# A change to a kernel

A Trainium2 kernel in Tile. Each change is traced through the code before it is run; then its result is given, and at the end why.

## The inputs

From the reference program:

~~~python
D_MODEL = 1024
BATCH = 1
SEQ = 512
DEPTH = 2
GRID_W = 64
CTX_LEN = 256
HEAD_DIM = 64
ATTN_DIM = D_MODEL // 2
N_Q_HEADS = ATTN_DIM // HEAD_DIM
N_KV_HEADS = N_Q_HEADS // 4
Q_PER_KV = N_Q_HEADS // N_KV_HEADS
KV_DIM = N_KV_HEADS * HEAD_DIM
GMLP_DIM = D_MODEL - ATTN_DIM
GMLP_GROUP_DIM = 128
N_GMLP_GROUPS = GMLP_DIM // GMLP_GROUP_DIM
CHUNK = 128
MIX_DIM = ATTN_DIM + GMLP_DIM
IN_DIM = ATTN_DIM + 2 * KV_DIM + 2 * GMLP_DIM
FF_DIM = 4 * D_MODEL
Q_BLOCK = 128
ROPE_THETA = 10000.0
EPS = 1e-6
N_MOD = 6
kernel_name = "hybrid_gmlp_gqa_prefix_dit"
_drawn_inputs = setup_inputs
def setup_inputs(seed: int = 0) -> dict:
    key = jax.random.key(seed)
    ks = jax.random.split(key, 17)
    f32 = jnp.float32
    nrm = lambda k, shape, s: (jax.random.normal(k, shape, f32) * s)
    gain = lambda k, shape: 1.0 + 0.02 * jax.random.normal(k, shape, f32)
    return {
        "x": nrm(ks[0], (BATCH, SEQ, D_MODEL), 1.0),
        "c": nrm(ks[1], (BATCH, D_MODEL), 1.0),
        "ctx": nrm(ks[2], (BATCH, CTX_LEN, D_MODEL), 1.0),
        "c_ctx": nrm(ks[3], (D_MODEL,), 1.0),
        "w_mod": nrm(ks[4], (DEPTH, D_MODEL, N_MOD * D_MODEL), D_MODEL ** -0.5),
        "b_mod": nrm(ks[5], (DEPTH, N_MOD * D_MODEL), 0.02),
        "norm1_g": gain(ks[6], (DEPTH, D_MODEL)),
        "w_in": nrm(ks[7], (DEPTH, D_MODEL, IN_DIM), D_MODEL ** -0.5),
        "q_norm_g": gain(ks[8], (DEPTH, HEAD_DIM)),
        "k_norm_g": gain(ks[9], (DEPTH, HEAD_DIM)),
        "gmlp_norm_g": gain(ks[10], (DEPTH, GMLP_DIM)),
        "w_spatial": nrm(ks[11], (DEPTH, N_GMLP_GROUPS, CHUNK, CHUNK), CHUNK ** -0.5),
        "b_spatial": gain(ks[12], (DEPTH, N_GMLP_GROUPS, CHUNK)),
        "w_out": nrm(ks[13], (DEPTH, MIX_DIM, D_MODEL), MIX_DIM ** -0.5),
        "norm2_g": gain(ks[14], (DEPTH, D_MODEL)),
        "w_ff1": nrm(ks[15], (DEPTH, D_MODEL, FF_DIM), D_MODEL ** -0.5),
        "w_ff2": nrm(ks[16], (DEPTH, FF_DIM, D_MODEL), FF_DIM ** -0.5),
    }
def setup_inputs(seed=0):
    import zlib
    import numpy as np
    out = dict(_drawn_inputs(seed))
    spreads = {}
    factors = {'ctx': 3.367,
     'norm1_g': 4.145,
     'q_norm_g': 8.0,
     'k_norm_g': 8.0,
     'gmlp_norm_g': 7.095,
     'b_spatial': 7.271,
     'norm2_g': 2.863}
    for name, (base, spread) in spreads.items():
        noise = np.random.default_rng([zlib.crc32(name.encode()), seed]).standard_normal(out[name].shape)
        drawn = base * np.exp(spread * noise) if base else spread * noise
        out[name] = __import__('jax').numpy.asarray(drawn.astype(out[name].dtype))
    for name, factor in factors.items():
        out[name] = (out[name] * factor).astype(out[name].dtype)
    return out
~~~

## The kernel

This version passes the check below. Parts that the changes do not touch are left out, as marked.

~~~python
from contextlib import ExitStack, nullcontext
import numpy as np
import concourse.bass as bass
import concourse.tile as tile
from concourse import mybir
from concourse._compat import with_exitstack
F32 = mybir.dt.float32
F32R = mybir.dt.float32r
I32 = mybir.dt.int32
AF = mybir.ActivationFunctionType
ALU = mybir.AluOpType
AX = mybir.AxisListType
D = 1024
KT = 8
SEQ = 512
CTX = 256
T = SEQ + CTX
DEPTH = 2
HD = 64
EPS = 1e-6
GELU_A = 0.044715
GELU_S = GELU_A * float(np.sqrt(2.0 / np.pi))
PK1 = {"c": (0, 8), "cc": (8, 16), "bmod": (16, 112), "ng": (112, 144), "gn": (144, 152), "ident": (152, 280), "sel": (280, 312)}
PK2 = {"qg": (0, 64), "kg": (64, 128), "bs": (128, 640)}
LATE = (3, None)
PAR = {"KF": 1, "XO": 1, "MS": 3, "KB": 6, "S0": 200.0, "S2": 1.0, "BK": 1, "CS": 0, "S1": 2400.0, "NS": 2, "CX": 0,
# ... lines 27 to 32 left out
def once(fn):
    left = [fn]
    return lambda: left.pop()() if left else None
class Flow:
    def __init__(self):
        self.vt = 0.0
        self.todo = []
        self.n = 0
        self.fillers = []
        self.busy = False
    def defer(self, delay, fn):
        self.n += 1
        self.todo.append((self.vt + delay, self.n, fn))
        self.todo.sort(key=lambda e: e[:2])
    def tick(self, ns=0.0):
        self.vt += ns
        if self.busy:
            return
        self.busy = True
        while self.todo and self.todo[0][0] <= self.vt:
            self.todo.pop(0)[2]()
        self.busy = False
# ... lines 55 to 67 left out
    def fill0(self, until):
        while self.vt < until:
            self.vt = max(self.vt, min([until] + [e[0] for e in self.todo]))
            self.tick()
    def step(self):
        while self.fillers:
            try:
                if next(self.fillers[0]) != "wait":
                    break
                return
            except StopIteration:
                self.fillers.pop(0)
        self.tick()
    def drain(self):
        while self.todo:
            self.fill(self.todo[0][0] + 1e-6)
    def run_fillers(self):
        while self.fillers:
            self.fill(self.vt + 1.0)
FILL0 = "mmoooooooomomom.mom.mom.mom.mo.oo"
EARLY = [f"A{i}" for i in range(7, 3, -1)] + [f"B{i}" for i in range(7)] + ["C0", "C1"] + [f"A{i}" for i in range(7, 3, -1)]
PLAN = (("w0", "w1", "x0", "kv", "A0", "u2", "A1", "A2", "x1", "B0", "B1", "B2"),
# ... lines 90 to 131 left out
def trunk(ctx: ExitStack, tc: tile.TileContext, xT, pk1, pk2, rope, wsT, w_mod, w_tok, w_u, w_out, w_ff1, w_ff2, outT):
    nc = tc.nc
    vec, act, pe, pool_e = nc.vector, nc.scalar, nc.tensor, nc.gpsimd
    fl = Flow()
    const = ctx.enter_context(tc.tile_pool(name="const", bufs=1))
    units = ctx.enter_context(tc.tile_pool(name="units", bufs=1))
    ring = ctx.enter_context(tc.tile_pool(name="ring", bufs=1))
    tmp = ctx.enter_context(tc.tile_pool(name="tmp", bufs=1))
    psum = ctx.enter_context(tc.tile_pool(name="psum", bufs=1, space=bass.MemoryType.PSUM))
    seq = [0]
    def nm(s):
        seq[0] += 1
        return f"{s}_{seq[0]}"
    def unit(tag, shape, dt=F32R):
        return units.tile(shape, dt, tag=tag, name=nm(tag))
    def tw(shape, dt=F32):
        return tmp.tile(shape, dt, tag="w", name=nm("w"), bufs=3)
    def tsm(shape, dt=F32):
        return tmp.tile(shape, dt, tag="s", name=nm("s"), bufs=3)
    def tk(shape, dt=F32R):
        return tmp.tile(shape, dt, tag="k", name=nm("k"), bufs=1)
    def small(n, dt=F32, tag="m", bufs=9):
        return tmp.tile([128, n], dt, tag=tag, name=nm(tag), bufs=bufs)
    def pa():
        return psum.tile([128, 1024], F32, tag="a", name=nm("pa"), bufs=2)
    def pb(shape=(128, 512)):
        return psum.tile(list(shape), F32, tag="b", name=nm("pb"), bufs=2)
    def pt(shape=(128, 512)):
        return psum.tile(list(shape), F32, tag="t", name=nm("pt"), bufs=2)
    def mm(out, a, b, start, stop, n):
        pe.matmul(out, a, b, start=start, stop=stop)
        fl.vt += max(n / 2.4, 113.0) + 3.0
    def split(hi, lo, src, eng=None):
        act.copy(hi, src)
        (eng or vec).tensor_tensor(out=lo, in0=src, in1=hi.bitcast(F32), op=ALU.subtract)
# ... lines 167 to 170 left out
    RING = 4
    held = []
    def convert():
        if held:
            split(*held.pop(0))
    def pump():
        while state["live"] < RING and state["pos"] < len(order):
# ... lines 178 to 189 left out
            elif key[0] == "mod":
                two = [ring.tile([128, 1024], F32, tag=t, name=nm(t), bufs=RING) for t in ("hi", "lo")]
# ... lines 192 to 197 left out
            else:
                raw = ring.tile([128, 1024], F32, tag="raw", name=nm("raw"), bufs=2)
# ... lines 200 to 204 left out
            hi = ring.tile([128, 1024], F32R, tag="hi", name=nm("hi"), bufs=RING)
            lo = ring.tile([128, 1024], F32R, tag="lo", name=nm("lo"), bufs=RING)
# ... lines 207 to 213 left out
    def settle():
        state["live"] -= state["freed"]
        state["freed"] = 0
        pump()
    def take(*key):
        if not ready:
            settle()
        k, hi, lo = ready.pop(0)
        assert k == key, (k, key)
        return hi, lo
    def release(n=1):
        state["freed"] += n
        fl.defer(PAR["REL"], settle)
# ... lines 227 to 235 left out
        vec.tensor_tensor(out=t, in0=y, in1=y, op=ALU.mult)
        vec.scalar_tensor_tensor(out=t, in0=t, scalar=-0.703952253, in1=v, op0=ALU.mult, op1=ALU.mult)
        vec.scalar_tensor_tensor(out=y, in0=t, scalar=1.681914091, in1=y, op0=ALU.add, op1=ALU.mult)
        vec.tensor_tensor(out=t, in0=y, in1=y, op=ALU.mult)
        vec.tensor_tensor(out=r, in0=t, in1=v, op=ALU.mult)
        vec.tensor_scalar(t, r, 0.375, -1.25, op0=ALU.mult, op1=ALU.add)
        vec.tensor_tensor(out=t, in0=t, in1=r, op=ALU.mult)
        vec.scalar_tensor_tensor(out=y, in0=t, scalar=1.875, in1=y, op0=ALU.add, op1=ALU.mult)
        return y
    c1 = const.tile([128, 312], F32, name="c1")
# ... lines 246 to 248 left out
    ones = const.tile([128, 128], F32, name="ones")
    pool_e.memset(ones, 1.0)
    mhalf = const.tile([128, 8], F32, name="mhalf")
    pool_e.memset(mhalf, -0.5)
    X = [unit(f"X{i}", [128, 2, T], F32) for i in range(4)]
# ... lines 254 to 256 left out
    sc = const.tile([128, 8, 2], F32, name="silu")
    cin = c1[:, 0:16].rearrange("p (c k) -> p k c", c=2)
    act.activation(sc, cin, AF.Tanh, scale=0.5)
    vec.scalar_tensor_tensor(out=sc, in0=sc, scalar=1.0, in1=cin, op0=ALU.add, op1=ALU.mult)
    vec.tensor_scalar_mul(sc, sc, 0.5)
    S32 = const.tile([128, 8, 32], F32, name="S32")
    vec.tensor_copy(S32.rearrange("p k (r c) -> p k r c", c=2), sc.unsqueeze(2).broadcast_to([128, 8, 16, 2]))
    modT = [const.tile([128, 48, 2], F32, name=f"modT{l}") for l in range(DEPTH)]
    Amod = [[const.tile([128, 8, 2], F32, name=f"A{l}{w}") for w in range(2)] for l in range(DEPTH)]
    def mod_chunk(l, j, lag=1200.0):
        ps = pb()
        ns = PAR["NS"] if j < 4 else 4
        rows = ns * 32
        for kb in range(0, 4, ns // 2):
            ws_ = take("mod", l, j, kb)[:ns // 2]
            for k2 in range(ns):
                k = kb * 2 + k2
                q = k2 * 32
                pe.matmul(ps[q:q + 32, :], S32[:, k, :], ws_[k2 // 2][:, k2 % 2 * 512:(k2 % 2 + 1) * 512], start=k < ns, stop=k >= KT - ns)
            fl.vt += PAR["MV"] * ns
            if j > 3:
                release()
            if kb < 4 - ns // 2:
                yield
        tr = (tw if l == 0 and j < 4 else tsm)([128, 512])
        vec.transpose(tr[0:rows], ps[0:rows])
        def fin():
            p4 = pt((128, 4, 2))
            for a in range(4):
                pe.matmul(p4[a * 32:a * 32 + 32], P1("sel")[0:rows], tr[0:rows].rearrange("p (m a i) -> p a m i", m=4, a=4)[:, a, :, 0:2], start=True, stop=True)
            mod_store(l, j, p4)
        if lag:
            fl.defer(lag, fin)
        else:
            fin()
        yield
    def mod_wide(l):
        raw = tk([128, 2, 512], F32)
        def load(i):
            j, k = divmod(i, KT)
            if j < 12:
                (nc.gpsimd if PAR["MQ"] else nc.sync).dma_start(raw[:, k % 2, :], w_mod[l, j, k // 2][:, (k % 2) * 512:(k % 2) * 512 + 512])
        load(0)
        for j in range(12):
            conds = range(2 if j < 4 else 1)
            acc = unit("C1", [128, 2, 512], F32)
            for k in range(KT):
                w = raw[:, k % 2, :]
                load(j * KT + k + 1)
                for cond in conds:
                    a, s = acc[:, cond, :], sc[:, k, cond:cond + 1]
                    if cond in PAR["MP"]:
                        if k == 0:
                            act.activation(a, w, AF.Copy, scale=s)
                        else:
                            p = tsm([128, 512])
                            act.activation(p, w, AF.Copy, scale=s)
                            pool_e.tensor_tensor(out=a, in0=a, in1=p, op=ALU.add)
                    elif k == 0:
                        vec.tensor_scalar_mul(a, w, s)
                    else:
                        vec.scalar_tensor_tensor(out=a, in0=w, scalar=s, in1=a, op0=ALU.mult, op1=ALU.add)
                if k not in PAR["YK"]:
                    yield
            nc_ = len(conds)
            part = small(32).rearrange("p (c b) -> p c b", c=2)
            for cond in conds:
                tr = tsm([128, 512])
                vec.transpose(tr, acc[:, cond, :])
                vec.tensor_reduce(out=part[:, cond, :], in_=tr.rearrange("p (b i) -> p b i", i=32), axis=AX.X, op=ALU.add)
                if cond in PAR["YC"]:
                    yield
            p4 = pt((128, 2, 4))
            for a in range(4):
                pe.matmul(p4[a * 32:a * 32 + 32, 0:nc_], P1("sel"), part.rearrange("p c (m a) -> p c m a", a=4)[:, 0:nc_, :, a], start=True, stop=True)
            mod_store(l, j, p4[:, 0:nc_].rearrange("p b a -> p a b"), nc_)
            if nc_ == 1:
                yield
    def mod_store(l, j, src, nc_=2):
        b0 = PK1["bmod"][0] + l * 48 + j * 4
        vec.tensor_tensor(out=modT[l][:, j * 4:j * 4 + 4, 0:nc_], in0=src, in1=c1[:, b0:b0 + 4].unsqueeze(2).broadcast_to([128, 4, nc_]), op=ALU.add)
        if j // 2 in (1, 4):
            w, k0 = (0 if j // 2 == 1 else 1), (j % 2) * 4
            g0 = PK1["ng"][0] + (l * 2 + w) * 8 + k0
            vec.scalar_tensor_tensor(out=Amod[l][w][:, k0:k0 + 4, 0:nc_], in0=modT[l][:, j * 4:j * 4 + 4, 0:nc_], scalar=1.0,
                                     in1=c1[:, g0:g0 + 4].unsqueeze(2).broadcast_to([128, 4, nc_]), op0=ALU.add, op1=ALU.mult)
    cx = kv0 = None
    ET = mybir.EngineType
    EN = {"D": ET.DVE, "P": ET.PE, "A": ET.Activation, "G": ET.Pool}
    def region(name):
        e = PAR["RM"].get(name, "")
        return tc.manual_schedule(engines={EN[c] for c in e}) if e else nullcontext()
    def run(gen):
        for _ in gen:
            fl.tick()
    class Norm:
        def __init__(self, l, w, off, n, cond):
            self.l, self.w, self.off, self.n, self.cond = l, w, off, n, cond
            self.acc = None
            self.tagn = 1 << (2 * l + w)
        def step(self, k):
            off, n = self.off, self.n
            if k == 0:
                tg = "acc0" if off == 0 else "acc1"
                self.acc = tmp.tile([128, n], F32, tag=tg, name=nm(tg), bufs=1)
                act.activation(self.acc, xk(0)[:, off:off + n], AF.Square)
                return
            sq = (tw if self is cx and PAR['SQ'] else tsm)([128, n])
            act.activation(sq, xk(k)[:, off:off + n], AF.Square)
            eng = pool_e if k < 7 and PAR["NP"] & self.tagn or self is cx else vec
            eng.tensor_tensor(out=self.acc, in0=self.acc, in1=sq, op=ALU.add)
        def sums(self, *others):
            every = (self,) + others
            ps = pt()
            o = 0
            for a in every:
                for t in range(a.n // 128):
                    pe.matmul(ps[:, o:o + 1], a.acc[:, t * 128:(t + 1) * 128], ones[:, 0:1], start=True, stop=True)
                    o += 1
            v = small(o)
            vec.tensor_scalar(v, ps[:, 0:o], 1.0 / D, EPS, op0=ALU.mult, op1=ALU.add)
            r = rsqrt(v, o, self.l)
            o = 0
            for a in every:
                a.diag(r[:, o:o + a.n // 128])
                o += a.n // 128
        def diag(self, r):
            nt = self.n // 128
            self.dg = tw([128, nt, 128])
            vec.tensor_copy(self.dg, r.unsqueeze(2).broadcast_to([128, nt, 128]))
        def bcast(self):
            self.bc = pt()
            for t in range(self.n // 128):
                pe.transpose(self.bc[:, t * 128:t * 128 + 128], self.dg[:, t, :], ident)
        def apply(self, h, ks=range(KT), between=None):
            l, w, off, n, cond = self.l, self.w, self.off, self.n, self.cond
            B = lambda k: modT[l][:, w * 24 + k, cond:cond + 1]
            def low(k, t):
                (pool_e if k % 2 < PAR['LP'].get('%d%d%d' % (l, w, off // 256), 0) else vec).scalar_tensor_tensor(out=h[k][:, 1, off:off + n], in0=t, scalar=B(k), in1=h[k][:, 0, off:off + n].bitcast(F32), op0=ALU.add, op1=ALU.subtract)
            last = None
            for k in ks:
                t = tsm([128, n])
                vec.scalar_tensor_tensor(out=t, in0=xk(k)[:, off:off + n], scalar=Amod[l][w][:, k, cond:cond + 1], in1=self.bc[:, 0:n], op0=ALU.mult, op1=ALU.mult)
                act.activation(h[k][:, 0, off:off + n], t, AF.Identity, bias=B(k))
                if last:
                    low(*last)
                last = (k, t)
                if between:
                    between(k)
            low(*last)
        def finish_later(self, h, d1=None):
            def one():
                self.sums()
                fl.defer(d1 or PAR["N1%d%d" % (self.l, self.w)], two)
            def two():
                self.bcast()
                self.apply(h)
            fl.defer(PAR["N0%d%d" % (self.l, self.w)], one)
    class TokProj:
        def __init__(self, l, grp, h, npair, sink):
            self.h, self.npair, self.sink, self.left = h, npair, sink, npair
            self.key = ("tok", l, grp)
            self.wb = {}
            self.early = PAR["BK"] == 1 and kv0 is None
        def passes(self, k):
            if k // 4 not in self.wb:
                self.wb[k // 4] = take(*self.key, k // 4)
            hi, lo = self.wb[k // 4]
            c = slice((k % 4) * 256, (k % 4 + 1) * 256)
            hk = self.h[k]
            return lambda ts: ((hk[:, 0, ts], hi[:, c]), (hk[:, 0, ts], lo[:, c]), (hk[:, 1, ts], hi[:, c]))
        def bank(self, tp):
            ps = (pt if self.early else pb)((128, 2, 256))
            self.left -= 1
            for t in range(2):
                ts = slice((tp * 2 + t) * 128, (tp * 2 + t + 1) * 128)
                for k in range(KT):
                    for i, (a, b) in enumerate(self.passes(k)(ts)):
                        mm(ps[:, t, :], a, b, k == 0 and i == 0, k == KT - 1 and i == 2, 256)
                    if k % 4 == 3:
                        if self.left == 0 and t == 1:
                            release()
                        fl.tick()
            self.sink(tp, ps)
            fl.tick()
        def wide(self, ks=range(KT)):
            if 0 in ks:
                self.left -= 2
                self.ps = [pa().rearrange("p (t n) -> p t n", t=2) for _ in range(2)]
            for k in ks:
                for t in range(4):
                    ts = slice(t * 128, t * 128 + 128)
                    for i, (a, b) in enumerate(self.passes(k)(ts)):
                        mm(self.ps[t // 2][:, t % 2, 0:256], a, b, k == 0 and i == 0, k == KT - 1 and i == 2, 256)
                fl.tick()
            if KT - 1 in ks:
                for tp in range(2):
                    self.sink(tp, self.ps[tp][:, :, 0:256])
    DENSE = {0: ((0, 384), (384, 384)), 1: ((0, 512),)}
    def fm_mms(dst, pairs, off, n):
        tot, i = 3 * len(pairs), 0
        for whi, wlo, rhi, rlo in pairs:
            for a, b in ((whi, rhi), (whi, rlo), (wlo, rhi)):
                mm(dst, a, b[:, off:off + n], i == 0, i == tot - 1, n)
                i += 1
    def w8(wb, R):
        whi, wlo = wb
        return [(whi[:, k * 128:k * 128 + 128], wlo[:, k * 128:k * 128 + 128], R[k][:, 0, :], R[k][:, 1, :]) for k in range(KT)]
    def w4(wb, m, R):
        whi, wlo = wb
        o = (m % 2) * 128
        return [(whi[:, k * 256 + o:k * 256 + o + 128], wlo[:, k * 256 + o:k * 256 + o + 128], R[k][:, 0, :], R[k][:, 1, :]) for k in range(4)]
    def consts(l):
        k2 = const.tile([128, 640], F32, tag="k2", name=nm("k2"))
# ... lines 471 to 474 left out
        G = const.tile([128, 2, 2, 4, 64], F32, tag="G", name=nm("G"))
# ... lines 476 to 482 left out
        wr = ring.tile([128, 512], F32, tag="raw", name=nm("raw"), bufs=2)
        nc.sync.dma_start(wr, wsT[l])
        ws = const.tile([128, 2, 512], F32R, tag="ws", name=nm("ws"))
        split(ws[:, 0, :], ws[:, 1, :], wr)
        vec.tensor_scalar_mul(P2("bs"), P2("bs"), 0.5)
        gnh = const.tile([128, 4], F32, tag="gnh", name=nm("gnh"))
# ... lines 489 to 491 left out
    def layer(l, h, nxt, K, kv=None, kv0=0):
        last = l == DEPTH - 1
        TQ = SEQ if last else T
        NP = TQ // 256
        dense = DENSE[l]
        nd, dn = len(dense), dense[0][1]
        P2, G, ws, gnh = K
        kA = unit("B0", [128, 2, T])
        kB = unit("B1", [128, 2, T])
        V = unit("B2", [128, 6, 2, 128])
        Q = []
        def qk(ps4, tp, nh, which):
            sq = tsm([128, 2, nh, 64])
            act.activation(sq, ps4, AF.Square)
            ss = small(2 * nh)
            vec.tensor_reduce(out=ss.rearrange("p (a b) -> p a b", b=nh), in_=sq, axis=AX.X, op=ALU.add)
            t1 = tw([128, 2, nh, 64])
            if tp < 2:
                bcast = lambda a: a.unsqueeze(2).broadcast_to([128, 2, nh, a.shape[-1]])
                vec.tensor_tensor(out=t1, in0=ps4, in1=bcast(G[:, which, 0, tp * 2:tp * 2 + 2, :]), op=ALU.mult)
                t2 = tsm([128, 2, nh, 64])
                for hf in range(2):
                    o, i = slice(hf * 32, hf * 32 + 32), slice(32 - hf * 32, 64 - hf * 32)
                    vec.tensor_tensor(out=t2[:, :, :, o], in0=ps4[:, :, :, i], in1=bcast(G[:, which, 1, tp * 2:tp * 2 + 2, o]), op=ALU.mult)
                (pool_e if l in PAR['R1'] else vec).tensor_tensor(out=t1, in0=t1, in1=t2, op=ALU.add)
            else:
                g = P2(("qg", "kg")[which]).unsqueeze(1).unsqueeze(1).broadcast_to([128, 2, nh, 64])
                vec.tensor_tensor(out=t1, in0=ps4, in1=g, op=ALU.mult)
            vec.tensor_scalar(ss, ss, 1.0 / HD, EPS, op0=ALU.mult, op1=ALU.add)
            r = rsqrt(ss, 2 * nh, l)
            (pool_e if l in PAR['R2'] else vec).tensor_tensor(out=t1, in0=t1, in1=r.rearrange("p (a b) -> p a b", b=nh).unsqueeze(3).broadcast_to([128, 2, nh, 64]), op=ALU.mult)
            return t1
        def stack(t1, nh, which):
            stk = tk([128, 2, nh, 192 if which else 128])
            act.copy(stk[:, :, :, 0:64], t1)
            (pool_e if l in PAR['SK'] else vec).tensor_tensor(out=stk[:, :, :, 64:128], in0=t1, in1=stk[:, :, :, 0:64].bitcast(F32), op=ALU.subtract)
            if which:
                act.copy(stk[:, :, :, 128:192], t1)
            return stk
        def turn(stk, tp, plan):
            for dst, hs in plan:
                p = pt()
                for i, (hh, c0) in enumerate(hs):
                    for t in range(2):
                        o = i * 256 + t * 128
                        pe.transpose(p[:, o:o + 128], stk[:, t, hh, c0:c0 + 128].bitcast(F32), ident)
                act.copy(dst[:, :, tp * 256:tp * 256 + 256], p.rearrange("p (h t) -> p h t", h=2))
            fl.vt += 110.0 * 4 * len(plan)
        turns = []
        def turned(t1, nh, which, tp, plan):
            late = []
            @once
            def one():
                stk = stack(t1, nh, which)
                late.append(once(lambda: turn(stk, tp, plan)))
                fl.defer(PAR["TURN%d" % l], late[0])
            def all_of_it():
                one()
                late[0]()
            turns.append(all_of_it)
            fl.defer(PAR["QK%d" % l], one)
        def sink_kv(tp, ps):
            t1 = qk(ps[:, :, 0:128].rearrange("p t (h d) -> p t h d", d=64), tp, 2, 1)
            vps = ps[:, :, 128:256].rearrange("p t (h d) -> p t h d", d=64)
            vd = V[:, tp * 2:tp * 2 + 2]
            act.copy(vd[:, :, :, 0:64], vps)
            vec.tensor_tensor(out=vd[:, :, :, 64:128], in0=vps, in1=vd[:, :, :, 0:64].bitcast(F32), op=ALU.subtract)
            turned(t1, 2, 1, tp, [(kA, [(0, 0), (1, 0)]), (kB, [(0, 64), (1, 64)])])
        def sink_q(grp):
            def f(tp, ps):
                if tp == 0:
                    for f_ in mixes if grp else ():
                        f_()
                    if not grp:
                        for f_ in mixes[0:NP]:
                            f_()
                        for g in range(2):
                            split_gm(g, f"G{g}", pool_e)
                    Q.extend(unit(f"B{3 + grp * 2 + i}", [128, 2, T]) for i in range(2))
                t1 = qk(ps.rearrange("p t (h d) -> p t h d", d=64), tp, 4, 0)
                turned(t1, 4, 0, tp, [(Q[grp * 2 + i], [(2 * i, 0), (2 * i + 1, 0)]) for i in range(2)])
            return f
        if kv is None:
            kv = TokProj(l, 0, h, 3, None)
        kv.sink = sink_kv
        with region('kv%d' % l):
            kv.wide(range(kv0, KT))
        U = [unit(f"C{i}", [128, 2, T], F32) for i in range(2)]
        def gelu2(dst, src, shape):
            t = tsm(shape)
            act.activation(t, src, AF.Square)
            vec.scalar_tensor_tensor(out=t, in0=t, scalar=1.0 / GELU_A, in1=src, op0=ALU.add, op1=ALU.mult)
            act.activation(t, t, AF.Tanh, scale=GELU_S)
            if dst is None:
                dst = t
            vec.scalar_tensor_tensor(out=dst, in0=t, scalar=1.0, in1=src, op0=ALU.add, op1=ALU.mult)
            return dst
        upart = {}
        def u_part(m, part):
            off, n = ((0, SEQ), (SEQ, CTX))[part]
            if part == 0:
                upart[m] = take("u", l, m)
            ps = (pt if PAR["BK"] == 2 and m and not part else pb)()[:, 0:n]
            fm_mms(ps, w8(upart[m], h), off, n)
            if part:
                release()
            fl.tick()
            gelu2(U[m // 2][:, m % 2, off:off + n], ps, [128, n])
        def u_tile(m):
            wb = take("u", l, m)
            ps = pb() if nd == 1 and m < 2 else pa()
            for i, (off, n) in enumerate(dense):
                fm_mms(ps[:, i * 512:i * 512 + n], w8(wb, h), off, n)
                if i == nd - 1:
                    release()
                fl.tick()
                u, src = U[m // 2][:, m % 2, off:off + n], ps[:, i * 512:i * 512 + n]
                if m == LATE[l]:
                    v = gelu2(None, src, [128, n])
                    pool_e.tensor_tensor(out=u, in0=v, in1=u, op=ALU.mult)
                else:
                    gelu2(u, src, [128, n])
        mixes = []
        def sink_g(gp):
            def f(tp, ps):
                v = gelu2(None, ps.rearrange("p t n -> p (t n)"), [128, 512])
                st = small(24, tag="bn", bufs=2).rearrange("p (a b) -> p a b", b=6)
                mv = small(8, tag="mv", bufs=2).rearrange("p (a b) -> p a b", b=2)
                for i in range(4):
                    vec.bn_stats(out=st[:, i, :], in_=v[:, i * 128:i * 128 + 128])
                    vec.bn_aggr(out=mv[:, i, :], in_=st[:, i, :])
                ve = small(4)
                vec.tensor_scalar(ve, mv[:, :, 1], 4 * EPS, None, op0=ALU.add)
                r = rsqrt(ve, 4, l)
                for i in range(4):
                    (pool_e if l in PAR['VG'] else vec).tensor_scalar(v[:, i * 128:i * 128 + 128], v[:, i * 128:i * 128 + 128], mv[:, i, 0:1], r[:, i:i + 1], op0=ALU.subtract, op1=ALU.mult)
                if len(mixes) > 1:
                    mixes[-2]()
                vg = unit(("B5", "B6")[len(mixes) % 2], [128, 2, 512])
                split(vg[:, 0, :], vg[:, 1, :], v, pool_e if l in PAR['VL'] else vec)
                @once
                def mixing():
                    mx = pt((128, 2, 256))
                    for g in range(2):
                        for t in range(2):
                            c = slice(t * 256 + g * 128, t * 256 + g * 128 + 128)
                            w = slice((gp * 2 + g) * 128, (gp * 2 + g) * 128 + 128)
                            for i, (a, b) in enumerate(((0, 0), (0, 1), (1, 0))):
                                mm(mx[:, g, t * 128:t * 128 + 128], vg[:, a, c], ws[:, b, w], i == 0, i == 2, 128)
                    u = U[gp][:, :, tp * 256:tp * 256 + 256]
                    e = tsm([128, 2, 256])
                    for g in range(2):
                        G_ = gp * 2 + g
                        to = u if G_ == LATE[l] else e
                        vec.scalar_tensor_tensor(out=to[:, g, :].rearrange("p (t q) -> p t q", t=2), in0=mx[:, g, :].rearrange("p (t q) -> p t q", t=2),
                                                 scalar=gnh[:, G_:G_ + 1], in1=P2("bs")[:, G_ * 128:G_ * 128 + 128].unsqueeze(1).broadcast_to([128, 2, 128]),
                                                 op0=ALU.mult, op1=ALU.add)
                    gs = [g for g in range(2) if gp * 2 + g != LATE[l]]
                    gs = slice(gs[0], gs[-1] + 1)
                    pool_e.tensor_tensor(out=u[:, gs], in0=e[:, gs], in1=u[:, gs], op=ALU.mult)
                mixes.append(mixing)
                fl.defer(PAR["G%d" % l], mixing)
            return f
        GM = []
        def split_gm(g, home, eng):
            gm = unit(home, [128, 2, T])
            src = U[g // 2][:, g % 2, 0:TQ]
            act.copy(gm[:, 0, 0:TQ], src)
            eng.tensor_tensor(out=gm[:, 1, 0:TQ], in0=src, in1=gm[:, 0, 0:TQ].bitcast(F32), op=ALU.subtract)
            GM.append(gm)
        with region('proj%d' % l):
            gproj = {}
            for s in PLAN[l]:
                if s[0] == "u":
                    u_tile(int(s[1]))
                elif s[0] in "wx":
                    u_part(int(s[1]), "wx".index(s[0]))
                elif s == "kv":
                    kv.bank(2)
                else:
                    gp = "AB".index(s[0])
                    if s[1] == "0":
                        gproj[gp] = TokProj(l, 3 + gp, h, NP, sink_g(gp))
                    gproj[gp].bank(int(s[1]))
        with region('q%d' % l):
            for g in range(2):
                qp = TokProj(l, 1 + g, h, NP, sink_q(g))
                for tp in range(NP):
                    qp.bank(tp)
            if LATE[l] is not None:
                u_tile(LATE[l])
        def make_gm():
            for g in range(2, 4):
                split_gm(g, f"A{g}", pool_e if g > 2 or l == 0 else vec)
        def gate(i, m, off, n, src):
            for a, b, cond in ((0, SEQ, 0), (SEQ, T, 1)):
                s, e = max(a, off), min(b, off + n)
                if s < e:
                    xs = xk(m)[:, s:e]
                    vec.scalar_tensor_tensor(out=xs, in0=src[:, s - off:e - off], scalar=modT[l][:, i * 8 + m, cond:cond + 1], in1=xs, op0=ALU.mult, op1=ALU.add)
        def proj4(keys, R, i, passes, bank, post=None, gates=None):
            wbs = {}
            for pi, parts in enumerate(passes):
                while gates and not gates[pi]():
                    yield "wait"
                for m in range(8):
                    if m // 2 not in wbs:
                        wbs[m // 2] = take(*keys, m // 2)
                    for q, (off, n) in enumerate(parts):
                        if bank == "b":
                            dst = pb()[:, 0:n]
                        else:
                            if q == 0:
                                banks = [pb(), pt()] if m % 3 == 2 else (lambda p: [p[:, 0:512], p[:, 512:1024]])(pa())
                            dst = banks[q][:, 0:n]
                        fm_mms(dst, w4(wbs[m // 2], m, R), off, n)
                        gate(i, m, off, n, dst)
                        if pi == len(passes) - 1 and q == len(parts) - 1 and m % 2:
                            release()
                        if post:
# ... lines 712 to 714 left out
        def attn_tile(j, blk, hh, qt, st):
# ... lines 716 to 721 left out
            for o in range(0, nk, 512):
                n = min(512, nk - o)
                for i, kk in enumerate((kA, kB)):
                    mm(ps[:, o:o + n], Q[j][:, hh, qs], kk[:, kvh, koff + o:koff + o + n], i == 0, i == 1, n)
            nmx = small(1)
            vec.tensor_reduce(out=nmx, in_=ps[:, 0:nk], axis=AX.X, op=ALU.max, negate=True)
            p = tw([128, nk])
            sm = small(1)
            act.activation(p, ps[:, 0:nk], AF.Exp, bias=nmx, accum_out=sm)
            rv = small(1)
            vec.reciprocal(rv, sm)
            if hh == 0:
                st["rc", qt] = small(128, tag="rc", bufs=4)
            pool_e.tensor_copy(st["rc", qt][:, hh * 64:hh * 64 + 64], rv.broadcast_to([128, 64]))
            def second():
                if qt == 0:
                    st[hh] = (unit(f"A{4 + 2 * hh}", [128, nkt, 256]), unit(f"A{5 + 2 * hh}", [128, nkt, 256]))
                pth, ptl = st[hh]
                d = slice(qt * 128, qt * 128 + 128)
                step = min(3, nkt)
                for k0 in range(0, nkt, step):
                    tp_ = pt()
                    for kt in range(k0, k0 + step):
                        pe.transpose(tp_[:, (kt - k0) * 128:(kt - k0) * 128 + 128], p[:, kt * 128:kt * 128 + 128], ident)
                    src = tp_[:, 0:step * 128].rearrange("p (a b) -> p a b", b=128)
                    act.copy(pth[:, k0:k0 + step, d], src)
                    vec.tensor_tensor(out=ptl[:, k0:k0 + step, d], in0=src, in1=pth[:, k0:k0 + step, d].bitcast(F32), op=ALU.subtract)
                fl.vt += 110.0 * nkt
                if qt == 1:
                    fl.defer(PAR["PV%d" % l], third)
            def third():
                if hh == 0:
                    st["mix"] = tmp.tile([128, 256], F32, tag="mix", name=nm("mix"), bufs=1)
# ... lines 755 to 762 left out
                if hh == 1:
                    for q in range(2):
                        pe.transpose(o[:, 256 + q * 128:384 + q * 128], st["rc", q], ident)
                    fl.vt += 220.0
                t = tmp.tile([64, 256], F32, tag="pv", name=nm("pv"), bufs=1)
                act.copy(t, o[64:128, 0:256])
                vec.tensor_tensor(out=mix[hh * 64:hh * 64 + 64, :], in0=o[0:64, 0:256], in1=t, op=ALU.add)
                if hh == 1:
                    vec.tensor_tensor(out=mix, in0=o[:, 256:512], in1=mix, op=ALU.mult)
                    b = slice(blk * 256, blk * 256 + 256)
                    split(Q[j][:, 0, b], Q[j][:, 1, b], mix, pool_e if l in PAR['QP'] else vec)
                    done[ctxq] += 1
            fl.defer(PAR["T%d" % l] if not ctxq else PAR["TC"], second)
# ... lines 776 to 793 left out
        def gm_out():
            make_gm()
            yield from proj4(("out", l, 0), GM, 2, [dense], "b")
        def mods(js):
            for j in js:
                yield from mod_chunk(0, j)
        def mixed(a, b):
            for c in FILL0:
                if c == ".":
                    yield "wait"
                else:
                    next(a if c == "o" else b)
                    yield
            yield from a
            yield from b
# ... lines 809 to 816 left out
        def finish2(nr):
            if not h2:
                h2.extend(unit(f"A{k}", [128, 2, T]) for k in range(8))
            nr.finish_later(h2)
        def outpost(m, off):
            nr = n2[off]
            nr.step(m)
            if m == 7:
                if done[0] == 8:
                    finish2(nr)
                else:
                    held.append(nr)
# ... lines 829 to 841 left out
        H = {}
        def relu2(m, src, off, n):
            hd = H[m]
            r = tw([128] + list(src.shape[1:]))
            act.activation(r, src, AF.Relu)
            hi = hd[:, 0, off:off + n]
            lo = hd[:, 1, off:off + n]
            if len(src.shape) == 3:
                hi, lo = (a.rearrange("p (a b) -> p a b", a=src.shape[1]) for a in (hi, lo))
            act.activation(hi, r, AF.Square)
            vec.tensor_tensor(out=r, in0=r, in1=r, op=ALU.mult)
            vec.tensor_tensor(out=lo, in0=r, in1=hi.bitcast(F32), op=ALU.subtract)
        def ff1_first():
# ... lines 855 to 857 left out
            for pi, (off, n, _) in enumerate(order2):
                ps = [pa() for _ in range(2)]
                dst = [ps[m // 2][:, (m % 2) * 512:(m % 2) * 512 + n] for m in range(4)]
                w = [w8(wbs[m], h2) for m in range(4)]
                seq_ = [(k, m) for k in range(KT) for m in range(4)]
                if pi:
                    seq_ = [(k, m) for ms in PAR["FG%d" % l] for k in range(KT) for m in ms]
                for k, m in seq_:
                    whi, wlo, rhi, rlo = w[m][k]
                    for i, (a, b) in enumerate(((whi, rhi), (whi, rlo), (wlo, rhi))):
                        mm(dst[m], a, b[:, off:off + n], k == 0 and i == 0, k == KT - 1 and i == 2, n)
                    if k == KT - 1:
                        relu2(m, dst[m], off, n)
                        if pi:
# ... lines 872 to 874 left out
        def ff1(m):
            wb = take("ff1", l, m)
            ps = pa()
            H[m] = unit(hslots[m % 8], [128, 2, T])
            for i, (off, n) in enumerate(dense):
                fm_mms(ps[:, i * 512:i * 512 + n], w8(wb, h2), off, n)
                if i == nd - 1:
                    release()
                fl.tick()
                if i == 0:
                    more()
            src = ps.rearrange("p (a b) -> p a b", a=2)[:, 0:nd, 0:dn] if nd > 1 else ps[:, 0:dn]
            relu2(m, src, 0, TQ)
        fl.drain()
        with region('ff%d' % l):
            ff1_first()
        if not last:
            K1.append(consts(l + 1))
        wide = None if last else mod_wide(l + 1)
        def more(n=1):
            for _ in range(n):
                if wide is not None:
                    next(wide, None)
        def steady(chs):
            for ch in chs:
# ... lines 900 to 902 left out
                R = [H.pop(ch * 4 + kk) for kk in range(4)]
# ... lines 904 to 907 left out
                elif end:
# ... lines 909 to 911 left out
                    def post(m, off):
                        nr = n1[off]
                        nr.step(m)
                        if m == 7:
                            if not nxt:
                                nxt.extend(unit(f"A{k}", [128, 2, T]) for k in range(8))
                            nr.finish_later(nxt, None if off == 0 else PAR["NC"])
                for n, _ in enumerate(proj4(("ff2", l, ch), R, 5, passes, "b" if end else "a", post)):
                    fl.tick()
                    if n % 2 == 1 and not end:
                        more()
                if not end:
                    for i in range(1, 4):
                        ff1(ch * 4 + 4 + i)
                        more()
        ET = mybir.EngineType
        eng = {"": (), "D": {ET.DVE}, "PD": {ET.PE, ET.DVE}, "P": {ET.PE}, "DQ": {ET.DVE, ET.Pool}, "DA": {ET.DVE, ET.Activation}, "DAG": {ET.DVE, ET.Activation, ET.Pool}, "A": {ET.Activation}, "AG": {ET.Activation, ET.Pool}, "DG": {ET.DVE, ET.Pool}, "G": {ET.Pool}, "PDA":{ET.PE, ET.DVE, ET.Activation}}[PAR["FM%d" % l]]
        if eng:
            with tc.manual_schedule(engines=eng):
                steady(range(PAR["FC"]))
            with region('ffz%d' % l):
                steady(range(PAR["FC"], 8))
        else:
            steady(range(8))
    def start():
        nonlocal held
        for k in range(KT):
            lat.step(k)
        run(mod_chunk(0, 0, PAR["S0"]))
        lat.sums()
        run(mod_chunk(0, 2, PAR["S2"]))
        convert()
        lat.bcast()
        fl.tick(PAR["S2"])
        lat.apply(h0, range(4))
        kv0.passes(0)
        run(mod_chunk(0, 1, PAR["S1"]))
        for k in range(KT if PAR['CL'] == 0 else 0):
            cx.step(k)
        g = mod_chunk(0, 3, 1.0)
        for k in range(4):
            next(g)
            if k == 3:
                convert()
            kv0.wide([k])
            fl.tick()
        fl.tick(1.0)
        lat.apply(h0, range(4, KT), lambda k: convert() if k == 6 else None)
        for k in range(KT if PAR['CL'] == 1 else 0):
            cx.step(k)
        if PAR["CS"] == 0:
            cx.sums()
        kv0.wide(range(4, PAR["KB"]))
        if PAR["CS"] == 1:
            cx.sums()
    if PAR["KF"]:
        pump()
    K0 = consts(0)
    lat, cx = Norm(0, 0, 0, 512, 0), Norm(0, 0, 512, 256, 1)
    h0 = [unit(f"A{k}", [128, 2, T]) for k in range(8)]
    kv0 = TokProj(0, 0, h0, 3, None)
    ET = mybir.EngineType
    MSS = {1: {ET.PE}, 2: {ET.PE, ET.Activation}, 3: {ET.PE, ET.DVE}, 4: {ET.PE, ET.DVE, ET.Activation}}
# ... lines 975 to 981 left out
    held = None
    cx.bcast()
    cx.apply(h0)
    h1, K1 = [], []
    layer(0, h0, h1, K0, kv0, PAR["KB"])
    layer(1, h1, None, K1[0])
_ORDER = ["xT", "pk1", "pk2", "rope", "wsT", "w_mod", "w_tok", "w_u", "w_out", "w_ff1", "w_ff2"]
def _layout(x, c, ctx, c_ctx, w_mod, b_mod, norm1_g, w_in, q_norm_g, k_norm_g, gmlp_norm_g, w_spatial, b_spatial,
            w_out, norm2_g, w_ff1, w_ff2):
    A = lambda a: np.asarray(a)
    C = np.ascontiguousarray
    f = np.float32
    L = DEPTH
    o = {}
    xt = np.concatenate([A(x)[0].T, A(ctx)[0].T], axis=1)
    o["xT"] = C(xt.reshape(4, 2, 128, T).transpose(0, 2, 1, 3))
    col = lambda v: A(v).reshape(-1, 128).T
    ng = np.stack([A(norm1_g), A(norm2_g)], 1)
    o["pk1"] = C(np.concatenate([col(A(c)[0]), col(c_ctx), col(b_mod), col(ng), col(gmlp_norm_g), np.eye(128, dtype=f), np.tile(np.eye(32, dtype=f), (4, 1))], axis=1))
    perm = np.arange(64).reshape(2, 2, 16).transpose(1, 0, 2).reshape(64)
    rows = lambda a: np.broadcast_to(a[:, None, :], (L, 128, a.shape[-1]))
    o["pk2"] = C(np.concatenate([rows(A(q_norm_g)[:, perm]), rows(A(k_norm_g)[:, perm]), rows(A(b_spatial).reshape(L, 512))], axis=2))
    r = np.repeat(np.arange(SEQ // 64, dtype=f), 64)
    cl = np.tile(np.arange(64, dtype=f), SEQ // 64)
    inv = (10000.0 ** (-np.arange(16, dtype=f) / 16)).astype(f)
    ang = np.stack([r[:, None] * inv, cl[:, None] * inv], axis=1).astype(f).reshape(4, 128, 32)
    o["rope"] = C(np.stack([np.cos(ang), np.sin(ang)]).astype(f).transpose(2, 0, 1, 3))
    o["wsT"] = C(A(w_spatial).transpose(0, 3, 1, 2).reshape(L, 128, 512))
    o["w_mod"] = C(A(w_mod).reshape(L, 4, 2, 128, 12, 512).transpose(0, 4, 1, 3, 2, 5).reshape(L, 12, 4, 128, 1024))
    w = A(w_in)
    wq = w[:, :, 0:512].reshape(L, D, 8, 64)[..., perm].reshape(L, D, 512)
    wk = w[:, :, 512:640].reshape(L, D, 2, 64)[..., perm].reshape(L, D, 128)
    wt = np.concatenate([wk, w[:, :, 640:768], wq, w[:, :, 1280:1792]], axis=2)
    o["w_tok"] = C(wt.reshape(L, 2, 4, 128, 5, 256).transpose(0, 4, 1, 3, 2, 5).reshape(L, 5, 2, 128, 1024))
    o["w_u"] = C(w[:, :, 768:1280].reshape(L, 8, 128, 4, 128).transpose(0, 3, 2, 1, 4).reshape(L, 4, 128, 1024))
    wo = A(w_out).reshape(L, 2, 4, 128, 4, 256).transpose(0, 1, 4, 3, 2, 5).reshape(L, 2, 4, 128, 1024)
    o["w_out"] = C(wo[:, ::-1])
    o["w_ff1"] = C(A(w_ff1).reshape(L, 8, 128, 32, 128).transpose(0, 3, 2, 1, 4).reshape(L, 32, 128, 1024))
    o["w_ff2"] = C(A(w_ff2).reshape(L, 8, 4, 128, 4, 256).transpose(0, 1, 4, 3, 2, 5).reshape(L, 8, 4, 128, 1024))
    return o
def kernel(**inputs):
    import concourse.bacc as _bacc
    from concourse.bass_utils import run_bass_kernel_spmd as _run
    nc = _bacc.Bacc("TRN2", target_bir_lowering=False, num_devices=1, dynamic_dma_scratch_size=1024)
    lay = _layout(**inputs)
    arrays, args = {}, []
    for name in _ORDER:
        a = lay[name]
        arrays[f"in_{name}"] = a
        args.append(nc.dram_tensor(f"in_{name}", a.shape, mybir.dt.from_np(a.dtype), kind="ExternalInput").ap())
    out = nc.dram_tensor("out_T", (8, 128, SEQ), F32, kind="ExternalOutput").ap()
    with tile.TileContext(nc) as tc:
        trunk(tc, *args, out)
    r = _run(nc, [arrays], core_ids=[0])
    o = np.asarray(r.results[0]["out_T"]).reshape(D, SEQ)
    return np.ascontiguousarray(o.T)[None]
~~~

## The check

Each version is built for the chip and then run in the instruction-level simulator with its race detector on. The run must end, and the outputs must be finite and agree with the reference within bounds. A version can fail by a data race, a semaphore race, a deadlock, NaN or inf, wrong values, a read of memory that it has not written, or a refusal by the build. The simulator fills memory that was never written with NaN and refuses most reads of bytes that still belong to an earlier tile. Tile gives a tile its slot at its first write; tiles of one tag take their slots in the order in which the code first writes them, while other ready work may be reordered; a deadlock over slots is found when the kernel is built.

## Change 1, to the kernel above

~~~diff
--- before.py
+++ after.py
@@ -365,13 +365,24 @@
             act.activation(sq, xk(k)[:, off:off + n], AF.Square)
             eng = pool_e if k < 7 and PAR["NP"] & self.tagn or self is cx else vec
             eng.tensor_tensor(out=self.acc, in0=self.acc, in1=sq, op=ALU.add)
+        def pairs(self):
+            off, n = self.off, self.n
+            for i in range(4):
+                sq = tsm([128, 2, n]) if i else tmp.tile([128, 2, n], F32, tag="acc1", name=nm("acc1"), bufs=1)
+                act.activation(sq, X[i][:, :, off:off + n], AF.Square)
+                if i:
+                    pool_e.tensor_tensor(out=self.two, in0=self.two, in1=sq, op=ALU.add)
+                else:
+                    self.two = sq
         def sums(self, *others):
             every = (self,) + others
             ps = pt()
             o = 0
             for a in every:
                 for t in range(a.n // 128):
-                    pe.matmul(ps[:, o:o + 1], a.acc[:, t * 128:(t + 1) * 128], ones[:, 0:1], start=True, stop=True)
+                    parts = [a.acc] if a.acc is not None else [a.two[:, 0], a.two[:, 1]]
+                    for i, p in enumerate(parts):
+                        pe.matmul(ps[:, o:o + 1], p[:, t * 128:(t + 1) * 128], ones[:, 0:1], start=i == 0, stop=i == len(parts) - 1)
                     o += 1
             v = small(o)
             vec.tensor_scalar(v, ps[:, 0:o], 1.0 / D, EPS, op0=ALU.mult, op1=ALU.add)
@@ -562,11 +573,6 @@
                 if tp == 0:
                     for f_ in mixes if grp else ():
                         f_()
-                    if not grp:
-                        for f_ in mixes[0:NP]:
-                            f_()
-                        for g in range(2):
-                            split_gm(g, f"G{g}", pool_e)
                     Q.extend(unit(f"B{3 + grp * 2 + i}", [128, 2, T]) for i in range(2))
                 t1 = qk(ps.rearrange("p t (h d) -> p t h d", d=64), tp, 4, 0)
                 turned(t1, 4, 0, tp, [(Q[grp * 2 + i], [(2 * i, 0), (2 * i + 1, 0)]) for i in range(2)])
@@ -652,13 +658,6 @@
                 mixes.append(mixing)
                 fl.defer(PAR["G%d" % l], mixing)
             return f
-        GM = []
-        def split_gm(g, home, eng):
-            gm = unit(home, [128, 2, T])
-            src = U[g // 2][:, g % 2, 0:TQ]
-            act.copy(gm[:, 0, 0:TQ], src)
-            eng.tensor_tensor(out=gm[:, 1, 0:TQ], in0=src, in1=gm[:, 0, 0:TQ].bitcast(F32), op=ALU.subtract)
-            GM.append(gm)
         with region('proj%d' % l):
             gproj = {}
             for s in PLAN[l]:
@@ -680,9 +679,14 @@
                     qp.bank(tp)
             if LATE[l] is not None:
                 u_tile(LATE[l])
+        GM = []
         def make_gm():
-            for g in range(2, 4):
-                split_gm(g, f"A{g}", pool_e if g > 2 or l == 0 else vec)
+            for g in range(4):
+                gm = unit(f"A{g}", [128, 2, T])
+                src = U[g // 2][:, g % 2, 0:TQ]
+                act.copy(gm[:, 0, 0:TQ], src)
+                (pool_e if g > 1 else vec).tensor_tensor(out=gm[:, 1, 0:TQ], in0=src, in1=gm[:, 0, 0:TQ].bitcast(F32), op=ALU.subtract)
+                GM.append(gm)
         def gate(i, m, off, n, src):
             for a, b, cond in ((0, SEQ, 0), (SEQ, T, 1)):
                 s, e = max(a, off), min(b, off + n)
@@ -946,8 +950,7 @@
         lat.apply(h0, range(4))
         kv0.passes(0)
         run(mod_chunk(0, 1, PAR["S1"]))
-        for k in range(KT if PAR['CL'] == 0 else 0):
-            cx.step(k)
+        cx.pairs()
         g = mod_chunk(0, 3, 1.0)
         for k in range(4):
             next(g)
@@ -1022,7 +1025,7 @@
 def kernel(**inputs):
     import concourse.bacc as _bacc
     from concourse.bass_utils import run_bass_kernel_spmd as _run
-    nc = _bacc.Bacc("TRN2", target_bir_lowering=False, num_devices=1, dynamic_dma_scratch_size=1024)
+    nc = _bacc.Bacc("TRN2", target_bir_lowering=False, num_devices=1)
     lay = _layout(**inputs)
     arrays, args = {}, []
     for name in _ORDER:
~~~

### Trace

1. The diff, hunk by hunk.
 - `Norm.pairs` is new. It puts `[128, 2, 256]` tiles in tags "acc1" (tmp, bufs=1) and "s" (bufs=3), reads X[0..3], and adds on Pool.
 - `sums` runs one or two matmuls per column of a "t" PSUM bank.
 - `sink_q` loses the forced `mixes[0:NP]` and the two `split_gm` calls into tags "G0" and "G1".
 - `split_gm` is removed, and `GM = []` moves below the "q" region.
 - `make_gm` now writes A0 to A3 for all four g.
 - `start` calls `cx.pairs()` in place of the `cx.step` loop.
 - `Bacc` loses `dynamic_dma_scratch_size=1024`, so the DMA scratch takes its default size.

2. `pairs`, run by hand. cx has off=512, n=256.
 - At i=0, ACT squares `X[0][:, :, 512:768]` into the acc1 tile, 2 x 256 fp32 = 2048 B, and `self.two = sq`.
 - At i=1, 2 and 3 an "s" tile of the same shape is squared, and Pool adds it into `self.two`.
 - Coverage: X[i] holds k = 2i and 2i+1, so four trips sum all eight k, with even k in half 0 and odd k in half 1.
 - Shapes agree on both sides of each operation. All operands are in SBUF, so Pool is legal.
 - The dependence of the Pool adds on the ACT squares is tracked by Tile, and each "s" slot is released only after its Pool reader. That place is sound.

3. Does `sums` mix the two halves or lose a partial sum?
 - `self.acc = None` is set in `__init__`. For cx, with no earlier `step`, `parts` is `[two[:, 0], two[:, 1]]`. For lat, whose `step` has run, it is `[a.acc]`.
 - For cx, t=0: the first matmul has start=True on column 0, and the second has start=False, stop=True on the same column. Then t=1 takes column 1 the same way.
 - The Trainium skill's PSUM page says a first matmul clears the written bits of the whole bank in its quadrants, but not the data. The start for column 1 comes after column 0's group is complete, so column 0 keeps its sum. Matmuls complete in program order. The two groups never interleave.
 - If the left-out value of `PAR['CL']` is 1, `cx.step` fills `acc` as well, and `sums` takes that one instead. The values are the same either way.

4. Removed mixing calls: does any mixing now come after a reader of U, or after its B5/B6 slot is wanted again?
 - Each mixing is wrapped in `once` and deferred by `fl.defer(PAR["G%d" % l], mixing)`, and all but the last two are also forced by `mixes[-2]()`.
 - In `sink_q(1)` at tp == 0, `for f_ in mixes if grp else (): f_()` runs every one left, before `Q.extend` creates B5 and B6 for grp 1. For grp 0 the new units are B3 and B4, which no vg uses.
 - In layer 0, `u_tile(3)` follows both q groups, so `U[1][:, 1]` holds its mixing factor when the late product multiplies it. In layer 1 LATE is None.
 - The order holds.

5. `make_gm` and the A tags.
 - `gm_out` calls `make_gm()` before `proj4` starts, and `GM.append` runs for g = 0..3, giving the order that the weight rows expect.
 - A0 to A3 held h, whose last readers (projections and `u_tile`) have been emitted by then. Attention takes `A{4 + 2 * hh}` and `A{5 + 2 * hh}`, so A4 to A7, and does not collide. h2 takes A0 to A7 later, after the GM projection.
 - U has complete columns 0..TQ. In layer 1 only 0..512 of each gm are written, and `DENSE[1]` reads only those.
 - DVE and Pool both take SBUF operands here. No fault appears, though the attention driver is partly left out.

6. Space. The scratch grows while G0 and G1 go. The skill's SBUF page gives 224 KiB active per partition and a 16 KiB descriptor scratch, leaving 208 KiB = 212992 B. Before, the limit was 229376 - 1024 = 228352 B. Bytes per partition, after the change:
 - const: c1 1248, ones 512, mhalf 32, silu 64, S32 1024, modT 768, Amod 256, k2 2560, G 4096, ws 4096, gnh 16 (32 if padded). The sum is 14672 to 14688.
 - units: X0-3, A0-7, B0-6 and C0-1 are 21 tags. Each is at most 2 x 768 x 4 = 6144, and B2 is 6 x 2 x 128 x 4 = 6144 too. The sum is 129024.
 - ring: hi 4 x 4096, lo 4 x 4096, raw 2 x 4096 = 40960.
 - tmp "w": `relu2` in layer 0 makes `[128, 2, 384]` = 3072, x 3 = 9216.
 - tmp "s": 2048 x 3 = 6144, which `pairs` leaves unchanged. "k": 2 x 4 x 128 x 4 = 4096.
 - tmp "m": `small(32)` = 128, x 9 = 1152. bn 192, mv 64, rc 512 x 4 = 2048.
 - tmp acc0 2048, acc1 now 2048, mix 1024, pv 1024. The tmp sum is 29056.

7. Total: 14672 + 129024 + 40960 + 29056 = 213712 B.
 - That is 720 B above 212992, before any tile in the left-out lines.
 - Check on the passing version: adding 12288 for G0 and G1 and taking off up to 1024 for acc1 gives about 224976 B, under 228352. So the count agrees with a build that passes.
 - Without the acc1 growth the new total would be about 212688 B, just under the limit. The widened acc1 tile matters as much as the scratch.

8. Can any two tags of the sum share bytes?
 - All pools are entered through `ctx.enter_context` in `trunk` and stay open to the end. Each tag reserves its `bufs` slots at its largest tile.
 - The tags counted have printed first writes. The sum is therefore a lower bound, and left-out lines can only raise it.
 - What remains uncertain is the exact default scratch and the allocator's margin.

9. Weighing. The dataflow changes in steps 2 to 5 close. The riskiest new access there is the two-matmul group in `sums`, closed by `start=i == 0` with groups run one after another. The space total does not close: with the default scratch, the pools ask for some 0.7 KiB more than a partition offers, on every schedule and before any instruction runs. The forecast is that the build will refuse the kernel for lack of SBUF space. The narrow margin leaves some room for a pass.

Verdict before the run: the build refuses it (chance of passing: 27 in 100).

### Result

The version was refused by the build.

~~~text
ValueError: Not enough space for pool "tmp" with 28.375 kb per partition, max_allocated=0 in MemoryType.SB. There was 27.5 kb per partition left
  Pool allocated at kernel.py:139
  line 1037, in kernel: trunk(tc, *args, out)
~~~

## Trying a fix

Step 7 found this: its tmp sum, 29056 B, is the message's 28.375 kb, against 27.5 kb left (28160 B), so 896 B are missing. The `pairs` line that widens "acc1" set 1024 B of it; "acc0" already holds 2048 B, free after `lat.sums()`.

~~~diff
--- before.py
+++ after.py
@@ -369,5 +369,5 @@
             off, n = self.off, self.n
             for i in range(4):
-                sq = tsm([128, 2, n]) if i else tmp.tile([128, 2, n], F32, tag="acc1", name=nm("acc1"), bufs=1)
+                sq = tsm([128, 2, n]) if i else tmp.tile([128, 2, n], F32, tag="acc0", name=nm("acc0"), bufs=1)
                 act.activation(sq, X[i][:, :, off:off + n], AF.Square)
                 if i:
~~~

The tmp pool falls to 28032 B, 27.375 kb, which leaves 128 B, provided that no left-out `Norm` widens "acc1" past 256 columns. The new tile waits for the matmuls of `lat.sums()`, which come earlier in the code and need nothing from `cx`, so no cycle over slots appears. The paired sums and the later mixing calls have yet to run; steps 2 to 5 hold for them. A pass is likely. Chance of passing: 86 in 100.

The patched version passed the check.

The patched version passed, which confirms that "tmp" fits with "acc1" no longer widened by `pairs`; it was not run on a chip. The patch cures the fault. It gives up only the chance for the first square of `pairs` to start before the matmuls of `lat.sums()` have read "acc0". The condition on left-out `Norm` tiles was a guess; by the arithmetic, the pass means that none takes "acc1" more than 128 B past 1024 B.

## Why change 1 failed

The rule that decides is that every tag keeps its `bufs` slots, at the size of its largest tile, for as long as its pool is open. It comes from the code's `ctx.enter_context` pools and the message. What protected these lines before was the 1024 B scratch, which made room even for G0 and G1. The change returned their 12288 B, but with a 16 KiB default the scratch took 15360 B more, and the widened "acc1" took another 1024 B. Taking back that last growth alone was enough to fit.

On a chip. The build refuses this version, so no program exists and nothing reaches a chip.

The trace in hindsight. The forecast was right, and for the right cause. Steps 6 to 8 decided it.

One remark of step 8 is false: not all the tags counted have printed first writes, since those of tiles such as c1, k2, G, gnh and X0 to X3 lie in left-out lines. Their `tile` calls are printed, and with a 16 KiB scratch the 184832 B taken before "tmp" is no less than the sum, so the count stands. Step 7's "720 B above" was given as a lower bound before left-out tiles; the other 176 B is likely padding and the allocator's margin that step 8 left open. Its remark that the build would just fit without the acc1 growth is borne out by the patched version.

The refusal narrows step 8's open doubt about the default scratch and the allocator's margin: the figures fit a 16 KiB scratch to within those 176 B.

Step 3 met a left-out value, `PAR['CL']`, and covered it either way; step 5 rested partly on the left-out attention driver. The patched version keeps the default scratch, `pairs`, the late `make_gm` and the removal of the mixing calls, so the check found no fault in them.

To carry over. When a change drops an explicit `dynamic_dma_scratch_size`, take the default scratch off the partition and add up every pool's tags in bytes, including any tag whose largest tile has grown, even where the same change removes large buffers.
